# A change to a kernel

A Trainium2 kernel in raw Bass. Each change is traced through the code before it is run; then its result is given, and at the end why.

## The inputs

From the reference program:

~~~python
D_MODEL = 2048
BATCH = 1
SEQ = 512
DEPTH = 1
CHUNK = 64
SSM_WIDTH = D_MODEL // 2
SSM_GROUP = 16
N_SSM_GROUPS = SSM_WIDTH // SSM_GROUP
SSM_STATE = 64
DT_MIN = 1e-3
DT_MAX = 1e-1
HEAD_DIM = 64
N_HEADS = (D_MODEL // 2) // HEAD_DIM
N_KV_HEADS = max(1, N_HEADS // 8)
Q_PER_KV = N_HEADS // N_KV_HEADS
ATTN_WIDTH = N_HEADS * HEAD_DIM
KV_WIDTH = N_KV_HEADS * HEAD_DIM
WINDOW = 128
WINDOW_CHUNKS = WINDOW // CHUNK
KEY_BLOCK = WINDOW_CHUNKS * CHUNK
D_FF = -(-8 * D_MODEL // (3 * 256)) * 256
OFF_U = 0
OFF_Q = OFF_U + SSM_WIDTH
OFF_K = OFF_Q + ATTN_WIDTH
OFF_V = OFF_K + KV_WIDTH
OFF_GA = OFF_V + KV_WIDTH
OFF_GB = OFF_GA + D_MODEL
IN_WIDTH = OFF_GB + D_MODEL
RMS_EPS = 1e-6
NEG_INF = -1e30
kernel_name = 'hybrid_s5_swa_sink_chunk_encoder'
_drawn_inputs = setup_inputs
def setup_inputs(seed: int = 0) -> dict:
    key = jax.random.key(seed)
    ks = jax.random.split(key, 24)
    f32 = jnp.float32
    def nrm(k, shape, scale):
        return jax.random.normal(k, shape, f32) * scale
    nl, g, p, c = DEPTH, N_SSM_GROUPS, SSM_STATE, SSM_GROUP
    n_idx = jnp.arange(p, dtype=f32)
    return {
        'x': nrm(ks[0], (BATCH, SEQ, D_MODEL), 1.0),
        'norm1_g': 1.0 + nrm(ks[1], (nl, D_MODEL), 0.01),
        'w_in': nrm(ks[2], (nl, D_MODEL, IN_WIDTH), D_MODEL ** -0.5),
        'lam_re': -0.5 + nrm(ks[3], (nl, g, p), 0.01),
        'lam_im': math.pi * n_idx + nrm(ks[4], (nl, g, p), 0.01),
        'log_dt': jax.random.uniform(ks[5], (nl, g), f32, math.log(DT_MIN), math.log(DT_MAX)),
        'b_re': nrm(ks[6], (nl, g, p, c), c ** -0.5),
        'b_im': nrm(ks[7], (nl, g, p, c), c ** -0.5),
        'c_re': nrm(ks[8], (nl, g, c, p), p ** -0.5),
        'c_im': nrm(ks[9], (nl, g, c, p), p ** -0.5),
        'd_skip': nrm(ks[10], (nl, g, c), 1.0),
        'w_glu': nrm(ks[11], (nl, SSM_WIDTH, SSM_WIDTH), SSM_WIDTH ** -0.5),
        'b_glu': nrm(ks[12], (nl, SSM_WIDTH), 0.01),
        'sinks': nrm(ks[13], (nl, N_HEADS), 1.0),
        'w_a': nrm(ks[14], (nl, SSM_WIDTH, D_MODEL), SSM_WIDTH ** -0.5),
        'w_b': nrm(ks[15], (nl, ATTN_WIDTH, D_MODEL), ATTN_WIDTH ** -0.5),
        'w_o': nrm(ks[16], (nl, D_MODEL, D_MODEL), D_MODEL ** -0.5),
        'norm2_g': 1.0 + nrm(ks[17], (nl, D_MODEL), 0.01),
        'w_gate': nrm(ks[18], (nl, D_MODEL, D_FF), D_MODEL ** -0.5),
        'w_up': nrm(ks[19], (nl, D_MODEL, D_FF), D_MODEL ** -0.5),
        'w_down': nrm(ks[20], (nl, D_FF, D_MODEL), D_FF ** -0.5),
        'normf_g': 1.0 + nrm(ks[21], (D_MODEL,), 0.01),
    }
def setup_inputs(seed=0):
    import zlib
    import numpy as np
    out = dict(_drawn_inputs(seed))
    spreads = {}
    factors = {'norm1_g': 8.0,
     'lam_re': 64.0,
     'b_re': 2.934,
     'b_im': 2.974,
     'c_re': 2.954,
     'c_im': 2.958,
     'b_glu': 60.434,
     'sinks': 3.484,
     'norm2_g': 31.38,
     'normf_g': 30.548}
    for name, (base, spread) in spreads.items():
        noise = np.random.default_rng([zlib.crc32(name.encode()), seed]).standard_normal(out[name].shape)
        drawn = base * np.exp(spread * noise) if base else spread * noise
        out[name] = __import__('jax').numpy.asarray(drawn.astype(out[name].dtype))
    for name, factor in factors.items():
        out[name] = (out[name] * factor).astype(out[name].dtype)
    return out
~~~

## The kernel

This version passes the check below. Parts that the changes do not touch are left out, as marked.

~~~python
import math
from contextlib import ExitStack
import numpy as np
import concourse.bass as bass
from concourse import mybir
F32 = mybir.dt.float32
F32R = mybir.dt.float32r
ACT = mybir.ActivationFunctionType
ALU = mybir.AluOpType
AX = mybir.AxisListType
P = 128
D = 2048
T = 512
TT = T // P
KT = D // P
HALF = 1024
HT = HALF // P
IN_W = 6400
OFF_Q, OFF_K, OFF_V, OFF_GATE = 1024, 2048, 2176, 2304
DFF = 5632
UNIT = KT * P
NG, GC, NS = 64, 16, 64
L = 8
# ... lines 24 to 31 stand in the diff
DK = [4, 4, 3]
NB = D // 512
EPS = 1e-6
NEG = -1e30
GELU_C = math.sqrt(2.0 / math.pi)
# ... lines 37 to 40 left out
U_GATE = 18
U_GLU = 50
U_AB = 54
U_O = 70
U_FF = 86
FB_UNITS = 2 * FT + NB * len(DK)
U_END = U_FF + FB * FB_UNITS
class Chain:
    def __init__(self, eng, sem):
        self.eng, self.sem, self.base, self.n, self.saved = eng, sem, 0, 0, []
    def __call__(self, ins):
        ins.then_inc(self.sem, 1)
        self.n += 1
        self.eng.wait_ge(self.sem, self.base + self.n)
    def enter(self, j, per):
        self.saved.append(self.base + self.n)
        self.base, self.n = self.saved[-1] + j * per, 0
    def leave(self, times, per):
        assert self.n == per, (self.n, per)
        self.base, self.n = self.saved.pop() + times * per, 0
def build(nc, x, norm1_g, w_in, lam_re, lam_im, log_dt, b_re, b_im, c_re, c_im, d_skip, w_glu, b_glu,
# ... lines 62 to 64 left out
    with ctx:
        base = -(-nc.sbuf_base // 32) * 32
        end = nc.sbuf_usable_end
        def at(name, shape, kb, dt=F32):
            off = base + int(kb * 1024)
            assert off + 4 * int(np.prod(shape[1:])) <= end, name
            return nc.alloc_sbuf_tensor_at(name, shape, dt, offset=off)
        def sem(name):
            return ctx.enter_context(nc.semaphore(name))
        raw = at("raw", [P, 2, UNIT], 0)
        w_hi = at("w_hi", [P, 2, UNIT], 16, F32R)
        w_lo = at("w_lo", [P, 2, UNIT], 32, F32R)
        act_hi = at("act_hi", [P, KT, T], 48, F32R)
        act_lo = at("act_lo", [P, KT, T], 80, F32R)
        ident = at("ident", [P, P], 112)
        vec_t = at("vec_t", [P, 48], 112.5)
        b_half = at("b_half", [P, HT], 112.6875)
        stat = at("stat", [P, 4, TT], 112.71875)
        sink = at("sink", [P, PAIRS], 112.78125)
        sink_raw = at("sink_raw", [P, 2 * PAIRS], 112.9375)
        row_max = at("row_max", [P, PAIRS], 112.8125)
        neg_max = at("neg_max", [P, PAIRS], 112.84375)
# ... lines 87 to 94 stand in the diff
        q_t = at("q_t", [P, PAIRS, T], A)
        cout = at("cout", [P, 2, GB, L + 1, GC], A + 16)
        tmp = at("tmp", [P, GB * (L + 1) * GC], A + 25)
        bb_pad = at("bb_pad", [P, 2, GB, 2 * GC], A + 29.5)
# ... lines 99 to 105 left out
        state = at("state", [P, M, 2, GP], A + 32)
        b_sb = at("b_sb", [P, 2, GP, GC], A + 48)
        c_sb = at("c_sb", [P, 2, GP, GC], A + 52)
# ... lines 109 to 114 stand in the diff
        dt_r = at("dt_r", [GP, 2], A + 92)
        bin_t = at("bin_t", [P, 2, GB, P], A + 60)
        k_row = at("k_row", [GP, GB, KPAD], A + 68)
        u2 = at("u2", [P, 2 * GB, M], A + 76)
        u_p = at("u_p", [P, 2, L, M], A + 80)
        b_in = at("b_in", [P, 2, GB, L, GC], A + 84)
# ... lines 121 to 124 left out
        cy = at("cy", [P, 2, GB, P], A + 64)
        toe = at("toe", [P, 2 * GB, P], A + 72)
        u2y = at("u2y", [P, 2 * GB, M], A + 80)
        y_sb = at("y_sb", [P, 2, GB, M], A + 84)
        st_c = at("st_c", [P, 2, GB, M], A + 88)
# ... lines 130 to 133 left out
        zz = at("zz", [P, HT, T], A + 64)
        y_in = at("y_in", [P, 2, T], A + 80)
        u_in = at("u_in", [P, 2, T], A + 84)
        g_v = at("g_v", [P, 2, T], A + 88)
# ... lines 138 to 145 left out
        bank = [ctx.enter_context(nc.psum_tensor(f"bank{i}", [P, 512], F32)) for i in range(8)]
# ... lines 147 to 149 left out
        units_done = sem("units_done")
        read_out = sem("read_out")
# ... lines 152 to 163 left out
        powers_ready = sem("powers_ready")
        tab_c, tab_b = sem("tab_c"), sem("tab_b")
        bint_done, bint_ready = sem("bint_done"), sem("bint_ready")
        k_done, krow_ready, krow_zero = sem("k_done"), sem("krow_ready"), sem("krow_zero")
        u_stored, u2_here, tab_stored = sem("u_stored"), sem("u2_here"), sem("tab_stored")
# ... lines 169 to 174 left out
        ytab_here, st_staged = sem("ytab_here"), sem("st_staged")
        y_done, y_ev, y_stored = sem("y_done"), sem("y_ev"), sem("y_stored")
        yin_here = [sem("yin_here0"), sem("yin_here1")]
        y_arg, y_tanh, zz_ready = sem("y_arg"), sem("y_tanh"), sem("zz_ready")
        zhi_ready, zlo_ready = sem("zhi_ready"), sem("zlo_ready")
# ... lines 180 to 193 left out
        win_v, glu_v, wa_v, wb_v = k_rows(w_in), k_rows(w_glu), k_rows(w_a), k_rows(w_b)
# ... lines 195 to 197 left out
        def slot(tile, p, width):
            return tile[:, p, :].rearrange("p (k n) -> p k n", n=width)
        def arrived(q, p):
            return 16 * q + 16
        block = ctx.enter_context(nc.Block())
        def apart(eng):
            eng.wait_ge(vec_ready, 1)
        @block.sync
        def _(sp):
            for t in range(TT):
                sp.dma_start(xt[:, t, :], x_v[:, t, :]).then_inc(x_here[t], 16)
            def load(u, p, src, dst, first=False):
                if not first:
                    sp.wait_ge(lo_ready, u - 1)
                sp.dma_start(dst, src).then_inc(raw_here[p], 16)
            def load_in(b, first=False):
                cols = [b * P, b * P + NBLK * P, b * (2 * P) + OFF_Q, b * (2 * P) + (OFF_Q + P)]
                for i, c in enumerate(cols):
                    load(4 * b + i, i % 2, win_v[:, :, bass.ds(c, P)], slot(raw, i % 2, P), first=first and i < 2)
            load_in(0, True)
            with sp.Fori(1, NBLK) as b:
# ... lines 219 to 228 stand in the diff
                for i in range(2):
                    cols = bass.ds(j * (2 * P) + i * P, P)
                    load(U_AB + 2 * j + i, i, wa_v[:, :, cols], slot(raw, i, P)[:, 0:HT])
                    sp.dma_start(slot(raw, i, P)[:, HT:KT], wb_v[:, :, cols]).then_inc(raw_here[i], 16)
            with sp.Fori(0, NB) as n:
# ... lines 234 to 247 left out
            sp.wait_ge(out_st, 16 * TT)
        @block.gpsimd
        def _(pool):
# ... lines 251 to 262 left out
            for i, w in enumerate((c_re, c_im)):
                for h in range(2):
                    pool.dma_start(par[:, 2 + i].rearrange("g a (c h p) -> g (a c) h p", h=2, p=NS)[:, :, h],
                                   w[0, GP * h:GP * h + GP]).then_inc(par_here, 16)
            pool.wait_ge(par_out, 4)
            pool.memset(k_row[:, :, 0:7 * GC], 0.0).then_inc(krow_zero, 1)
            with pool.Fori(0, NBLK) as b:
                for i in range(2):
                    pool.wait_ge(read_out, 4 * b + (i + 3))
# ... lines 272 to 278 stand in the diff
                                   u_s[b, :, L - 1 - r, :].rearrange("(j c) m -> c j m", c=GC)).then_inc(u2_here, 16)
                pool.wait_ge(tab_c, b + 1)
                apart(pool)
                pool.dma_start(cout_s[b].rearrange("p r g (l c) -> p (r g) (l c)", c=GC),
                               cout[:, :, :, 1:, :].rearrange("p r g l c -> p (r g) (l c)")).then_inc(tab_stored, 16)
                pool.wait_ge(krow_ready, 2 * b + 2)
                apart(pool)
                for h in range(2):
# ... lines 287 to 328 stand in the diff
            for i in range(2):
                for e in range(2):
                    pool.dma_start(gate_in[:, i, e, :], gate_s[16 * e + i]).then_inc(gin_here[i], 16)
            with pool.Fori(1, 8) as j:
# ... lines 333 to 337 left out
            pool.wait_ge(units_done, 2 + U_O)
# ... lines 339 to 342 left out
        def _(act):
            run = nc.scalar.activation
            def hi(q, p, here, n=UNIT):
                act.wait_ge(raw_here[p], here)
                act.wait_ge(units_done, 2 * q + (p + 1))
                run(w_hi[:, p, 0:n], raw[:, p, 0:n], ACT.Copy).then_inc(hi_ready, 1)
            def unit_done(q, p):
                act.wait_ge(units_done, 2 * q + (p + 3))
            def norm(src, dst, g0, c):
# ... lines 352 to 357 left out
                for t in (0, 1):
                    run(dst[:, t, :], src[:, t, :], ACT.Copy, scale=stat[:, 3, t:t + 1]).then_inc(xn_ready, 1)
# ... lines 360 to 363 left out
            def roots(c):
                act.wait_ge(var_ready, c + 1)
                run(stat[:, 2, :], stat[:, 1, :], ACT.Sqrt).then_inc(root_ready, 1)
                act.wait_ge(rstd_ready, c + 1)
            act.wait_ge(dt_here, 48)
            run(dt_r[:, :], dt_r[:, :], ACT.Exp).then_inc(dt_exp, 1)
            act.wait_ge(mag_arg, 1)
            run(lam[:, 2], lam[:, 2], ACT.Exp).then_inc(mag_ready, 1)
            act.wait_ge(ang_ready, 1)
            run(lam[:, 5], lam[:, 4], ACT.Sin, scale=0.5)
            run(lam[:, 6], lam[:, 4], ACT.Sin).then_inc(sin_ready, 1)
            act.wait_ge(vec_ready, 1)
            run(b_half[:, :], vec_t[:, 40:48], ACT.Copy, scale=0.5).then_inc(read_out, 2)
            norm(xt, xt, 0, 0)
            hi(0, 0, arrived(0, 0))
            def mixer_inputs(b, first):
                def step(i):
                    hi(2 * b + (i + 1) // 2, (i + 1) % 2, arrived(2 * b + (i + 1) // 2, 0))
                    unit_done(2 * b + i // 2, i % 2)
                for i in range(2):
# ... lines 384 to 389 stand in the diff
                        bank[2 + e][:, :].rearrange("p (g w) -> p g w", w=P), ACT.Copy).then_inc(bint_ready, 1)
                act.wait_ge(k_done, b + 1)
                if first:
                    act.wait_ge(krow_zero, 1)
                else:
                    act.wait_ge(tab_stored, 48 * b)
# ... lines 396 to 409 stand in the diff
            hi(8, 1, arrived(8, 1))
            unit_done(8, 0)
            act.wait_ge(pads, 1)
            run(k_pad[0:64, 0, CH:], bank[0][0:64, :], ACT.Copy).then_inc(kv_ev, 1)
            run(k_pad[64:P, 1, CH:], bank[0][64:P, :], ACT.Copy).then_inc(read_out, 1)
            act.wait_ge(kv_ev, 1)
            act.wait_ge(read_out, U_KV + 3)
            act.dma_start(k_pad[64:P, 0, CH:], k_pad[0:64, 0, CH:]).then_inc(kv_dup, 16)
            act.dma_start(k_pad[0:64, 1, CH:], k_pad[64:P, 1, CH:]).then_inc(kv_dup, 16)
            act.dma_start(bias[:, :, :], alibi_c[:, :, :]).then_inc(bias_here, 16)
# ... lines 420 to 435 stand in the diff
                act.wait_ge(neg_ready, n + 1)
                for j in range(PAIRS):
                    run(prob[:, j, :], score[:, j, :], ACT.Exp, bias=neg_max[:, j:j + 1], accum_out=den[:, j:j + 1])
                run(sink_e[:, :], sink_e[:, :], ACT.Exp).then_inc(exps, 1)
                gate(1)
                if y is not None:
                    y_part(y, 0)
                gate(2)
                for e in range(2):
                    act.wait_ge(pt_done, 2 * n + (e + 1))
                    run(prob_t[:, 4 * e:4 * e + 4, :], bank[4 + e][:, :].rearrange("p (j w) -> p j w", w=P), ACT.Copy
                        ).then_inc(pt_ready, 1)
                if y is not None:
                    y_part(y, 1)
                    act.wait_ge(y_ev, 2 * y + 2)
                    for t in range(L):
                        act.dma_start(y_s[y, :, t, :].rearrange("(j c) m -> c j m", c=GC),
                                      y_sb[16 * t:16 * t + 16].rearrange("p h g m -> p (h g) m")
                                      ).then_inc(y_stored, 16)
                gate(3)
            def y_part(b, h):
# ... lines 457 to 481 stand in the diff
                    if i > 0:
                        act.wait_ge(yalo_ready, n - 1)
                    run(g_v[:, e, :], bank[2 * e + i % 2][:, :], ACT.Tanh, scale=0.5, bias=b_half[:, n:n + 1]
                        ).then_inc(read_out if e else glu_t, 1)
                for e in range(2):
                    n = 2 * i + e
                    act.wait_ge(glu_m, n + 1)
                    run(ya_hi[:, n, :], g_v[:, e, :], ACT.Copy, scale=0.25).then_inc(yahi_ready, 1)
            def merge(j, last=False):
                q = U_AB // 2 + j
                for i in range(2):
# ... lines 493 to 499 left out
                    run(act_hi[:, 2 * j + i, :], mrg[:, i, :], ACT.Copy, scale=0.5).then_inc(mhi_ready, 1)
# ... lines 501 to 544 left out
        def _(dve):
            v = nc.vector
            own = Chain(dve, dve_own)
            def lo(u, p, n=UNIT):
                dve.wait_ge(hi_ready, u + 1)
                v.tensor_tensor(w_lo[:, p, 0:n], raw[:, p, 0:n], w_hi[:, p, 0:n].bitcast(F32), ALU.subtract
                                ).then_inc(lo_ready, 1)
# ... lines 552 to 571 left out
            for h in range(2):
                ins = v.tensor_scalar(lam[:, 2, h], lam[:, 0, h], dt_r[:, h:h + 1], None, ALU.mult)
# ... lines 574 to 591 left out
            for out_, (i0, i1), (i2, i3), op in ((10, (3, 0), (9, 1), ALU.add), (11, (9, 0), (3, 1), ALU.subtract)):
# ... lines 593 to 595 left out
                ins = v.tensor_tensor(lam[:, out_], lam[:, 7], lam[:, 12], ALU.mult)
# ... lines 597 to 605 left out
            for i in range(4):
                dst = (b_sb if i < 2 else c_sb)[:, i % 2]
# ... lines 608 to 617 left out
            def times(dst, n, xs, ys):
# ... lines 619 to 624 left out
                own(v.tensor_tensor(part(dst, 0), part(xs, 0), one(0), ALU.mult))
                own(v.tensor_tensor(part(dst, 0), part(dst, 0), t, ALU.subtract))
                own(v.tensor_tensor(t, part(xs, 1), one(0), ALU.mult))
                own(v.tensor_tensor(part(dst, 1), part(xs, 0), one(1), ALU.mult))
                own(v.tensor_tensor(part(dst, 1), part(dst, 1), t, ALU.add))
            times(2, 1, 1, 1)
# ... lines 631 to 639 stand in the diff
            t0 = tmp[:, 0:GP * GC].rearrange("p (g c) -> p g c", c=GC)
            t1 = tmp[:, GP * GC:2 * GP * GC].rearrange("p (g c) -> p g c", c=GC)
            own(v.tensor_tensor(t0, b_sb[:, 0], f_im, ALU.mult))
# ... lines 643 to 648 left out
            def tables(b, first):
                def blk(tile, r):
                    return tile[:, r, bass.ds(b * GB, GB), :]
                def pw(r, l0, n):
                    return powers[:, l0:l0 + n, r, bass.ds(b * GB, GB)].rearrange("p l g -> p g l")
                def product(out_, a, ar, pr, n, l0):
                    shape = [P, GB, n, GC]
                    return v.tensor_tensor(out_, blk(a, ar).unsqueeze(2).to_broadcast(shape),
# ... lines 657 to 663 stand in the diff
                    rows = slice(64 * h, 64 * h + 64)
                    for r in range(2):
                        v.tensor_copy(bb_pad[rows, r, :, GC * h:GC * h + GC], b_sb[rows, r, bass.ds(b * GB, GB), :])
                ct = tmp[:, :].rearrange("p (g l c) -> p g l c", l=L + 1, c=GC)
                own(product(ct, c_sb, 1, 1, L + 1, 0))
# ... lines 669 to 672 left out
                v.scalar_tensor_tensor(cout[:, 1].rearrange("p g l c -> p (g l c)"),
                                       cout[:, 1].rearrange("p g l c -> p (g l c)"), -1.0, tmp[:, :],
                                       ALU.mult, ALU.subtract).then_inc(tab_c, 1)
# ... lines 676 to 683 left out
                v.tensor_tensor(b_in[:, 1], b_in[:, 1], bt, ALU.add).then_inc(tab_b, 1)
# ... lines 685 to 692 left out
            dve.wait_ge(units_done, 2 + U_KV)
            dve.wait_ge(tab_stored, 16 * 3 * NBLK)
            v.memset(v_t[:, 0:CH], 0.0)
            v.memset(k_pad[:, :, 0:CH], 0.0).then_inc(pads, 1)
            lo(U_KV + 2, 0)
# ... lines 698 to 709 stand in the diff
                                        bank[2 + e][:, :].rearrange("p (j w) -> p j w", w=KEYS),
                                        bias[:, 4 * e:4 * e + 4, :], ALU.add))
                if first:
                    own(v.memset(score[:, :, 0:CH], NEG))
                own(v.tensor_reduce(row_max[:, :], score[:, :, :], AX.X, ALU.max))
# ... lines 715 to 767 stand in the diff
                        dve.wait_ge(glu_t, i + 1)
                    else:
                        dve.wait_ge(read_out, u + 3)
                    v.scalar_tensor_tensor(g_v[:, e, :], g_v[:, e, :], 1.0, zz[:, n, :], ALU.add, ALU.mult
                                           ).then_inc(glu_m, 1)
                for e in range(2):
                    n = 2 * i + e
                    dve.wait_ge(yahi_ready, n + 1)
                    v.scalar_tensor_tensor(ya_lo[:, n, :], g_v[:, e, :], 0.25, ya_hi[:, n, :].bitcast(F32),
                                           ALU.mult, ALU.subtract).then_inc(yalo_ready, 1)
            with dve.Fori(0, 8) as j:
                own.enter(j, 2)
                for i in range(2):
# ... lines 781 to 783 left out
                    dve.wait_ge(units_done, u + 3)
                    own(v.scalar_tensor_tensor(mrg[:, i, :], gate_in[:, i, 0, :], 1.0, bank[i][:, :],
                                               ALU.add, ALU.mult))
                    v.scalar_tensor_tensor(gate_in[:, i, 1, :], gate_in[:, i, 1, :], 1.0, bank[2 + i][:, :],
                                           ALU.add, ALU.mult).then_inc(read_out, 1)
                    dve.wait_ge(read_out, u + 3)
                    v.tensor_tensor(mrg[:, i, :], mrg[:, i, :], gate_in[:, i, 1, :], ALU.add).then_inc(mrg_ready, 1)
# ... lines 791 to 813 left out
            def ff_block(f, last=False):
                u0 = f * FB_UNITS + U_FF
# ... lines 816 to 852 left out
        def _(pe):
# ... lines 854 to 860 left out
            def tile_unit(u, p, out_):
                unit_here(u)
                for k in range(KT):
                    ins = three(out_, slot(w_hi, p, P)[:, k], slot(w_lo, p, P)[:, k], act_hi[:, k], act_lo[:, k],
                                k == 0, k == KT - 1)
                ins.then_inc(units_done, 1)
            def in_unit(u, p):
                pe.wait_ge(read_out, u + 1)
                tile_unit(u, p, bank[p][:, :])
            def norm(src, c):
                pe.wait_ge(xn_ready, TT * (c + 1))
                for k in range(KT):
# ... lines 873 to 876 left out
                    for t in range(TT):
                        ins = nc.tensor.transpose(bank[k % 8][:, t * P:(t + 1) * P], src[:, t, k * P:(k + 1) * P],
                                                  ident[:, :])
                    ins.then_inc(tr_done, 1)
            pe.wait_ge(const_here, 96)
            nc.tensor.transpose(bank[7][:, 0:48], vec_raw[:, :], ident[0:48, 0:48]).then_inc(units_done, 2)
            pe.wait_ge(par_here, 96)
            for i in range(4):
                for c in range(GC):
                    if i < 2:
                        src = par[:, i].rearrange("g h (p c) -> g (h p) c", c=GC)[:, :, c]
                    else:
                        src = par[:, i].rearrange("g a n -> g (a n)")[:, c * P:(c + 1) * P]
                    ins = nc.tensor.transpose(bank[i][:, c * GP:(c + 1) * GP], src, ident[0:GP, 0:GP])
            ins.then_inc(par_t, 1)
# ... lines 892 to 895 left out
            for i in range(4):
                ins = nc.tensor.transpose(bank[2][:, i * GP:(i + 1) * GP],
                                          lam[:, 8 + i].rearrange("g h p -> g (h p)"), ident[0:GP, 0:GP])
            ins.then_inc(par_t, 1)
# ... lines 900 to 905 stand in the diff
                        ins = nc.tensor.transpose(bank[2 + e][:, g * P:(g + 1) * P],
                                                  b_in[:, e // 2, 4 * (e % 2) + g].rearrange("p l c -> p (l c)"),
                                                  ident[:, :])
                    ins.then_inc(bint_done, 1)
                for g in range(GB):
                    for r in range(2):
# ... lines 912 to 918 stand in the diff
                    for g in range(GB):
                        for r in range(2):
# ... lines 921 to 927 stand in the diff
                u0 = 4 * n + U_GATE
                in_unit(u0, 0)
                pe.wait_ge(staged, n + 1)
                nc.tensor.transpose(bank[6][:, 0:P], v_ct[:, :], ident[:, :])
                for j in range(PAIRS):
                    for e in range(2):
                        rows = slice(64 * e, 64 * e + 64)
                        ins = mm(bank[2 + j // 4][rows, (j % 4) * KEYS:(j % 4 + 1) * KEYS], q_c[rows, j, :],
                                 k_c[rows, j // 4, :], start=True, stop=True)
                ins.then_inc(scores_done, 1)
                in_unit(u0 + 1, 1)
                if y is not None:
                    y_part(y, 0)
                in_unit(u0 + 2, 0)
                pe.wait_ge(prob_ready, n + 1)
                for j in range(PAIRS):
                    ins = nc.tensor.transpose(bank[4 + j // 4][:, (j % 4) * P:(j % 4 + 1) * P], prob[:, j, :],
                                              ident[:, :])
                    if j % 4 == 3:
                        ins.then_inc(pt_done, 1)
                if y is not None:
                    y_part(y, 1)
                in_unit(u0 + 3, 1)
                pe.wait_ge(pt_ready, 2 * n + 2)
                pe.wait_ge(vc_ready, n + 1)
                for kv in range(2):
                    for e in range(2):
                        ins = mm(bank[6][64 * e:64 * e + 64, 256 * kv:256 * kv + 256], v_c[:, 64 * kv:64 * kv + 64],
                                 prob_t[:, 4 * kv:4 * kv + 4, 64 * e:64 * e + 64], start=True, stop=True)
                ins.then_inc(pv_done, 1)
            def y_part(b, h):
                if h == 0:
                    pe.wait_ge(ytab_here, 16 * 17 * b + 16 * 17)
# ... lines 961 to 964 left out
                for g in range(GB):
                    o = bank[7][:, g * M:(g + 1) * M]
                    mm(o, toe[:, GB * h + g, :], u2y[:, GB * h + g, :], start=True, stop=False)
# ... lines 968 to 977 stand in the diff
                pe.wait_ge(read_out, u + 1)
                for k in range(HT):
                    if i == 0:
                        pe.wait_ge(zlo_ready, k + 1)
                    for e in range(2):
                        cols = slice(e * P, (e + 1) * P)
                        ins = three(bank[2 * e + p][:, :], slot(w_hi, p, 256)[:, k, cols],
                                    slot(w_lo, p, 256)[:, k, cols], act_hi[:, k], act_lo[:, k], k == 0, k == HT - 1)
                ins.then_inc(units_done, 1)
            pe.wait_ge(yblo_ready, 2)
            with pe.Fori(0, 8) as j:
                for i in range(2):
                    u = 2 * j + (U_AB + i)
                    unit_here(u)
                    pe.wait_ge(read_out, u + 1)
                    for e, (a_hi, a_lo) in ((1, (yb_hi, yb_lo)), (0, (ya_hi, ya_lo))):
                        if e == 0:
                            pe.wait_ge(yalo_ready, HT)
                        for k in range(HT):
                            ins = three(bank[2 * e + i][:, :], slot(w_hi, i, P)[:, HT * e + k],
                                        slot(w_lo, i, P)[:, HT * e + k], a_hi[:, k], a_lo[:, k], k == 0, k == HT - 1)
                    ins.then_inc(units_done, 1)
            def tok_unit(u, p, kt0, kn, s_hi, s_lo, first, last, w):
                unit_here(u)
                for t in range(TT):
                    if first:
                        pe.wait_ge(tok_free, w + (t + 1))
                    for k in range(kn):
                        toks = slice(t * P, (t + 1) * P)
                        ins = three(bank[4 + t][:, :], s_hi[:, kt0 + k, toks], s_lo[:, kt0 + k, toks],
# ... lines 1008 to 1019 left out
            with pe.Fori(0, FB) as f:
                u0 = f * FB_UNITS + U_FF
# ... lines 1022 to 1040 left out
    return np.ascontiguousarray(b.transpose(1, 2, 0, 3).reshape(P, PAIRS, KEYS), dtype=np.float32)
# ... lines 1042 to 1049 left out
    for n, shape in (("u_s", (NBLK, 2 * P, L, M)), ("cout_s", (NBLK, P, 2, GB, P)),
                     ("kp_s", (NBLK, GC, 2, GB, KPAD)), ("y_s", (NBLK, 2 * P, L, M)), ("gate_s", (32, P, T))):
# ... lines 1052 to 1056 left out
~~~

## The check

Each version is built for the chip and then run in the instruction-level simulator with its race detector on. The run must end, and the outputs must be finite and agree with the reference within bounds. A version can fail by a data race, a semaphore race, a deadlock, NaN or inf, wrong values, a read of memory that it has not written, or a refusal by the build. The simulator fills memory that was never written with NaN and refuses most reads of bytes that still belong to an earlier tile.

## Change 1, to the kernel above

~~~diff
--- before.py
+++ after.py
@@ -24,8 +24,10 @@
 M = T // L
 GP = NG // 2
 GB = 8
+SCAN = 7
 NBLK = GP // GB
 NCH, CH = 8, 64
+CH_Y, CH_Z = 2, 6
 PAIRS, HD = 8, 64
 KEYS = 128
 FB, FT = 4, 11
@@ -87,8 +89,7 @@
         den = at("den", [P, PAIRS], 112.875)
         sink_e = at("sink_e", [P, PAIRS], 112.90625)
         vec_raw = at("vec_raw", [48, P], 113)
-        ar8 = at("ar8", [P, 2, GP], 113.5)
-        ai8 = at("ai8", [P, 2, GP], 113.75)
+        a8 = at("a8", [P, 2, 2, GP], 113.5)
         A = 114
         xt = at("xt", [P, TT, D], A)
         x1 = at("x1", [P, TT, D], A)
@@ -109,6 +110,7 @@
         powers = at("powers", [P, L + 1, 2, GP], A + 56)
         ab_f = at("ab_f", [P, 4, GP], A + 58.25)
         p_tmp = at("p_tmp", [P, 5, GP], A + 58.75)
+        sc_w = at("sc_w", [P, SCAN + 1, 2, GP], A + 88)
         sc_t = at("sc_t", [P, 2, 2, GP], A + 90)
         par = at("par", [GP, 4, 2, NS * GC], A + 60)
         lam = at("lam", [GP, 16, 2, NS], A + 32)
@@ -219,10 +221,27 @@
                 load_in(b)
             load(U_KV, 0, win_v[:, :, OFF_K:OFF_K + P], slot(raw, 0, P))
             load(U_KV + 1, 1, win_v[:, :, OFF_V:OFF_V + P], slot(raw, 1, P))
-            with sp.Fori(0, 16) as j:
-                for i in range(2):
-                    load(U_GATE + 2 * j + i, i, win_v[:, :, bass.ds(j * (2 * P) + (OFF_GATE + i * P), P)],
-                         slot(raw, i, P))
+            def load_gates(n, y=None):
+                for i in range(4):
+                    load(4 * n + (U_GATE + i), i % 2, win_v[:, :, bass.ds(n * (4 * P) + (OFF_GATE + i * P), P)],
+                         slot(raw, i % 2, P))
+                    if y is not None and i == 1:
+                        sp.wait_ge(units_done, 4 * n + (2 + U_GATE - 1))
+                        sp.dma_start(cy[:, :, :, :], cout_s[y]).then_inc(ytab_here, 16)
+                        for r in range(L):
+                            sp.dma_start(toe[16 * r:16 * r + 16],
+                                         kp_s[y, :, :, :, 16 * r:16 * r + P].rearrange("c h g w -> c (h g) w")
+                                         ).then_inc(ytab_here, 16)
+                            sp.dma_start(u2y[16 * r:16 * r + 16, :, :],
+                                         u_s[y, :, L - 1 - r, :].rearrange("(j c) m -> c j m", c=GC)
+                                         ).then_inc(ytab_here, 16)
+            with sp.Fori(0, CH_Y) as n:
+                load_gates(n)
+            sp.wait_ge(tab_stored, 16 * 3 * NBLK)
+            with sp.Fori(CH_Y, CH_Z) as n:
+                load_gates(n, y=n - CH_Y)
+            with sp.Fori(CH_Z, NCH) as n:
+                load_gates(n)
             for i in range(4):
                 load(U_GLU + i, i % 2, glu_v[:, :, i * 256:(i + 1) * 256], slot(raw, i % 2, 256))
             with sp.Fori(0, 8) as j:
@@ -272,7 +291,7 @@
                     apart(pool)
                     pool.dma_start(u_s[b, i * P:(i + 1) * P], u_p[:, i]).then_inc(u_stored, 16)
                 pool.wait_ge(u_stored, 32 * b + 32)
-                pool.wait_ge(units_done, 4 * b + 2)
+                pool.wait_ge(units_done, 4 * b + 3)
                 apart(pool)
                 for r in range(L):
                     pool.dma_start(u2[16 * r:16 * r + 16, :, :],
@@ -287,42 +306,29 @@
                     pool.dma_start(kp_s[b, :, h], k_row[16 * h:16 * h + 16]).then_inc(tab_stored, 16)
             pool.wait_ge(state_in, 2 * NBLK)
             pool.wait_ge(powers_ready, 1)
-            with pool.Fori(0, M - 1) as m:
-                own.enter(m, 3)
-                prev, cur = state[:, m], state[:, m + 1]
-                pool.tensor_tensor(sc_t[:, 0], prev, ar8[:, :, :], ALU.mult)
-                own(pool.tensor_tensor(sc_t[:, 1], prev, ai8[:, :, :], ALU.mult))
-                own(pool.tensor_tensor(sc_t[:, 0], sc_t[:, 0], sc_t[:, 1, ::-1, :], ALU.add))
+            own(pool.tensor_copy(sc_w[:, 0], state[:, 0]))
+            with pool.Fori(0, (M - 1) // SCAN) as m:
+                own.enter(m, 3 * SCAN + 3)
+                own(pool.tensor_copy(sc_w[:, 1:], state[:, bass.ds(m * SCAN + 1, SCAN)]))
+                for i in range(SCAN):
+                    prev, cur = sc_w[:, i], sc_w[:, i + 1]
+                    own(pool.tensor_tensor(sc_t[:, :], prev.unsqueeze(1).to_broadcast([P, 2, 2, GP]), a8[:, :],
+                                           ALU.mult))
+                    own(pool.tensor_tensor(cur, cur, sc_t[:, 0], ALU.add))
+                    own(pool.tensor_tensor(cur, cur, sc_t[:, 1, ::-1, :], ALU.add))
                 apart(pool)
-                own(pool.tensor_tensor(cur, cur, sc_t[:, 0], ALU.add))
+                own(pool.tensor_copy(state[:, bass.ds(m * SCAN + 1, SCAN)], sc_w[:, 1:]))
+                own(pool.tensor_copy(sc_w[:, 0], sc_w[:, SCAN]))
+                own.leave((M - 1) // SCAN, 3 * SCAN + 3)
+            own(pool.memset(st_c[:, :, :, 0:1], 0.0))
+            with pool.Fori(0, NBLK) as b:
+                pool.wait_ge(units_done, 4 * b + (2 + U_GATE + 4 * CH_Y))
                 apart(pool)
-                own.leave(M - 1, 3)
-            own(pool.memset(st_c[:, :, :, 0:1], 0.0))
-            pool.wait_ge(tab_stored, 16 * 3 * NBLK)
-            with pool.Fori(0, NBLK) as b:
-                pool.wait_ge(units_done, 4 * b + (2 + U_GATE + 12))
-                apart(pool)
-                pool.dma_start(cy[:, :, :, :], cout_s[b]).then_inc(ytab_here, 16)
-                for r in range(L):
-                    pool.dma_start(toe[16 * r:16 * r + 16],
-                                   kp_s[b, :, :, :, 16 * r:16 * r + P].rearrange("c h g w -> c (h g) w")
-                                   ).then_inc(ytab_here, 16)
-                    pool.dma_start(u2y[16 * r:16 * r + 16, :, :],
-                                   u_s[b, :, L - 1 - r, :].rearrange("(j c) m -> c j m", c=GC)).then_inc(ytab_here, 16)
                 for r in range(2):
                     pool.tensor_copy(st_c[:, r, :, 1:M],
                                      state[:, 0:M - 1, r, bass.ds(b * GB, GB)].rearrange("p m g -> p g m")
                                      ).then_inc(st_staged, 1)
                 pool.wait_ge(y_stored, 128 * b + 128)
-            pool.wait_ge(units_done, 2 + U_GLU)
-            for n in range(HT):
-                if n >= 2:
-                    pool.wait_ge(zz_ready, n - 1)
-                h, b = n // NBLK, n % NBLK
-                pool.dma_start(y_in[:, n % 2, :], y_s[b, h * P:(h + 1) * P].rearrange("c t m -> c (t m)")
-                               ).then_inc(yin_here[n % 2], 16)
-                pool.dma_start(u_in[:, n % 2, :], u_s[b, h * P:(h + 1) * P].rearrange("c t m -> c (t m)")
-                               ).then_inc(yin_here[n % 2], 16)
             pool.wait_ge(zz_ready, HT)
             for i in range(2):
                 pool.wait_ge(gate_st[i], 16 * 16)
@@ -384,6 +390,8 @@
                     step(i)
                     run(u_p[:, i].rearrange("p s m -> p m s"), bank[i][:, :].rearrange("p (m s) -> p m s", s=L),
                         ACT.Copy).then_inc(read_out, 1)
+                step(2)
+                run(q_t[:, 2 * b, :], bank[0][:, :], ACT.Copy).then_inc(read_out, 1)
                 for e in range(4):
                     act.wait_ge(bint_done, 4 * b + (e + 1))
                     run(bin_t[:, e // 2, 4 * (e % 2):4 * (e % 2) + 4, :],
@@ -396,14 +404,12 @@
                 for e in range(2):
                     run(k_row[:, 4 * e:4 * e + 4, 7 * GC:], bank[6 + e][0:GP, :].rearrange("p (g w) -> p g w", w=P),
                         ACT.Copy).then_inc(krow_ready, 1)
-                step(2)
-                run(q_t[:, 2 * b, :], bank[0][:, :], ACT.Copy).then_inc(read_out, 1)
+                step(3)
+                run(q_t[:, 2 * b + 1, :], bank[1][:, :], ACT.Copy).then_inc(read_out, 1)
                 act.wait_ge(x_done, b + 1)
                 for r in range(2):
                     run(state[:, :, r, bass.ds(b * GB, GB)].rearrange("p m g -> p g m"),
                         bank[2 + r][:, :].rearrange("p (g m) -> p g m", m=M), ACT.Copy).then_inc(state_in, 1)
-                step(3)
-                run(q_t[:, 2 * b + 1, :], bank[1][:, :], ACT.Copy).then_inc(read_out, 1)
             mixer_inputs(0, True)
             with act.Fori(1, NBLK) as b:
                 mixer_inputs(b, False)
@@ -420,16 +426,33 @@
             hi(9, 0, arrived(9, 0))
             unit_done(8, 1)
             run(v_t[:, CH:], bank[1][:, :], ACT.Copy).then_inc(read_out, 1)
-            def gates(n, first=False, y=None):
+            def load_y(t):
+                h, b = t // NBLK, t % NBLK
+                if t == 0:
+                    act.wait_ge(y_stored, 16 * L * NBLK)
+                elif t >= 2:
+                    act.wait_ge(zz_ready, t - 1)
+                for dst, src in ((y_in, y_s), (u_in, u_s)):
+                    act.dma_start(dst[:, t % 2, :], src[b, h * P:(h + 1) * P].rearrange("c t m -> c (t m)")
+                                  ).then_inc(yin_here[t % 2], 16)
+            def gates(n, first=False, y=None, z=None):
                 q0 = 2 * n + U_GATE // 2
                 def gate(i):
                     hi(q0 + (i + 1) // 2, (i + 1) % 2, arrived(q0 + (i + 1) // 2, 0))
+                    if z is not None:
+                        if z + i == 0:
+                            load_y(0)
+                        if z + i + 1 < HT:
+                            load_y(z + i + 1)
                     unit_done(q0 + i // 2, i % 2)
                     if not (first and i < 2):
                         act.wait_ge(gate_st[i % 2], 32 * n + 16 * (i // 2))
                     run(gate_o[:, i % 2, :], bank[i % 2][:, :], ACT.Tanh, scale=0.5).then_inc(read_out, 1)
                     act.wait_ge(read_out, 4 * n + (U_GATE + i + 3))
                     act.dma_start(gate_s[4 * n + i], gate_o[:, i % 2, :]).then_inc(gate_st[i % 2], 16)
+                    if z is not None:
+                        act.wait_ge(y_arg, z + i + 1)
+                        run(g_v[:, i % 2, :], g_v[:, i % 2, :], ACT.Tanh, scale=GELU_C).then_inc(y_tanh, 1)
                 gate(0)
                 act.wait_ge(scores_done, n + 1)
                 run(v_c[:, :], bank[6][:, 0:P], ACT.Copy).then_inc(vc_ready, 1)
@@ -457,25 +480,25 @@
                 act.wait_ge(y_done, 2 * b + (h + 1))
                 run(y_sb[:, h], bank[7][:, :].rearrange("p (g m) -> p g m", m=M), ACT.Copy).then_inc(y_ev, 1)
             gates(0, first=True)
-            with act.Fori(1, 4) as n:
+            with act.Fori(1, CH_Y) as n:
                 gates(n)
-            with act.Fori(4, 8) as n:
-                gates(n, y=n - 4)
+            with act.Fori(CH_Y, CH_Z) as n:
+                gates(n, y=n - CH_Y)
+            for n in range(CH_Z, NCH):
+                gates(n, z=4 * (n - CH_Z))
+            for n in range(HT):
+                act.wait_ge(zz_ready, n + 1)
+                run(act_hi[:, n, :], zz[:, n, :], ACT.Copy, scale=0.5).then_inc(zhi_ready, 1)
+            hi(U_GLU // 2, 1, arrived(U_GLU // 2, 1))
             act.wait_ge(yb_ready, NCH)
             for e in range(2):
                 run(yb_hi[:, 4 * e:4 * e + 4, :], q_t[:, 4 * e:4 * e + 4, :], ACT.Copy).then_inc(ybhi_ready, 1)
-            for n in range(HT + 1):
-                if n < HT:
-                    act.wait_ge(y_arg, n + 1)
-                    run(g_v[:, n % 2, :], g_v[:, n % 2, :], ACT.Tanh, scale=GELU_C).then_inc(y_tanh, 1)
-                if n > 0:
-                    act.wait_ge(zz_ready, n)
-                    run(act_hi[:, n - 1, :], zz[:, n - 1, :], ACT.Copy, scale=0.5).then_inc(zhi_ready, 1)
             for i in range(2):
                 act.wait_ge(gate_st[i], 16 * 16)
             for i in range(4):
                 u = U_GLU + i
-                hi((u + 1) // 2, (u + 1) % 2, arrived((u + 1) // 2, 0) + (16 if u + 1 == U_AB else 0))
+                if i > 0:
+                    hi((u + 1) // 2, (u + 1) % 2, arrived((u + 1) // 2, 0) + (16 if u + 1 == U_AB else 0))
                 unit_done(u // 2, u % 2)
                 for e in range(2):
                     n = 2 * i + e
@@ -631,9 +654,9 @@
             times(3, 2, 1, 2)
             times(5, 4, 1, 4)
             for r in range(2):
-                v.tensor_copy(ar8[:, r], powers[:, L, 0, :])
-            v.tensor_scalar(ai8[:, 1], powers[:, L, 1, :], -1.0, None, ALU.mult)
-            v.tensor_copy(ai8[:, 0], powers[:, L, 1, :]).then_inc(powers_ready, 1)
+                v.tensor_copy(a8[:, 0, r], powers[:, L, 0, :])
+            v.tensor_scalar(a8[:, 1, 1], powers[:, L, 1, :], -1.0, None, ALU.mult)
+            v.tensor_copy(a8[:, 1, 0], powers[:, L, 1, :]).then_inc(powers_ready, 1)
             bshape = [P, GP, GC]
             f_re = ab_f[:, 2, :].unsqueeze(2).to_broadcast(bshape)
             f_im = ab_f[:, 3, :].unsqueeze(2).to_broadcast(bshape)
@@ -657,7 +680,7 @@
                                            pw(pr, l0, n).unsqueeze(3).to_broadcast(shape), ALU.mult)
                 lo(4 * b + 1, 1)
                 if not first:
-                    dve.wait_ge(units_done, 4 * b + 2)
+                    dve.wait_ge(k_done, b)
                     dve.wait_ge(tab_stored, 48 * b)
                     apart(dve)
                 for h in range(2):
@@ -698,12 +721,33 @@
             dve.wait_ge(bias_here, 16)
             dve.wait_ge(kv_dup, 32)
             dve.wait_ge(read_out, U_GATE + 2)
-            def attend(n, first=False):
+            def gelu_arg(t):
+                i = t % 2
+                dve.wait_ge(yin_here[i], 32 * (t // 2 + 1))
+                own(v.scalar_tensor_tensor(y_in[:, i, :], u_in[:, i, :], vec_t[:, 32 + t:33 + t], y_in[:, i, :],
+                                           ALU.mult, ALU.add))
+                own(v.tensor_tensor(g_v[:, i, :], y_in[:, i, :], y_in[:, i, :], ALU.mult))
+                own(v.tensor_scalar(g_v[:, i, :], g_v[:, i, :], 0.044715, 1.0, ALU.mult, ALU.add))
+                v.tensor_tensor(g_v[:, i, :], g_v[:, i, :], y_in[:, i, :], ALU.mult).then_inc(y_arg, 1)
+            def gelu(t):
+                i = t % 2
+                dve.wait_ge(y_tanh, t + 1)
+                v.scalar_tensor_tensor(zz[:, t, :].rearrange("p (m t) -> p t m", t=L),
+                                       g_v[:, i, :].rearrange("p (t m) -> p t m", t=L), 1.0,
+                                       y_in[:, i, :].rearrange("p (t m) -> p t m", t=L), ALU.add, ALU.mult
+                                       ).then_inc(zz_ready, 1)
+            def attend(n, first=False, z=None):
                 u0 = 4 * n + U_GATE
+                def lo_gelu(i):
+                    lo(u0 + i + 1, (i + 1) % 2)
+                    if z is not None:
+                        if i > 0:
+                            gelu(z + i - 1)
+                        gelu_arg(z + i)
                 v.tensor_scalar(q_c[:, :, :], q_t[:, :, bass.ds(n * CH, CH)], HD ** -0.5, None, ALU.mult)
                 v.tensor_copy(k_c[:, :, :], k_pad[:, :, bass.ds(n * CH, KEYS)])
                 v.tensor_copy(v_ct[:, :], v_t[:, bass.ds(n * CH, KEYS)]).then_inc(staged, 1)
-                lo(u0 + 1, 1)
+                lo_gelu(0)
                 dve.wait_ge(scores_done, n + 1)
                 for e in range(2):
                     own(v.tensor_tensor(score[:, 4 * e:4 * e + 4, :],
@@ -715,53 +759,42 @@
                 own(v.tensor_tensor(row_max[:, :], row_max[:, :], sink[:, :], ALU.max))
                 own(v.tensor_tensor(sink_e[:, :], sink[:, :], row_max[:, :], ALU.subtract))
                 v.tensor_scalar(neg_max[:, :], row_max[:, :], -1.0, None, ALU.mult).then_inc(neg_ready, 1)
-                lo(u0 + 2, 0)
+                lo_gelu(1)
                 dve.wait_ge(exps, n + 1)
                 own(v.tensor_tensor(den[:, :], den[:, :], sink_e[:, :], ALU.add))
                 own(v.reciprocal(den[:, :], den[:, :]))
                 v.tensor_tensor(prob[:, :, :], prob[:, :, :], den[:, :].unsqueeze(2).to_broadcast([P, PAIRS, KEYS]),
                                 ALU.mult).then_inc(prob_ready, 1)
-                lo(u0 + 3, 1)
-                lo(u0 + 4, 0)
+                lo_gelu(2)
+                lo_gelu(3)
                 dve.wait_ge(pv_done, n + 1)
                 v.tensor_scalar(q_t[:, :, bass.ds(n * CH, CH)], bank[6][:, :].rearrange("p (j w) -> p j w", w=CH),
                                 1.0, None, ALU.mult).then_inc(yb_ready, 1)
+                if z is not None:
+                    gelu(z + 3)
             attend(0, True)
-            with dve.Fori(1, NCH) as n:
+            with dve.Fori(1, CH_Z) as n:
                 own.enter(n - 1, 7)
                 attend(n)
-                own.leave(NCH - 1, 7)
+                own.leave(CH_Z - 1, 7)
+            for n in range(CH_Z, NCH):
+                attend(n, z=4 * (n - CH_Z))
+            for n in range(HT):
+                dve.wait_ge(zhi_ready, n + 1)
+                v.scalar_tensor_tensor(act_lo[:, n, :], zz[:, n, :], 0.5, act_hi[:, n, :].bitcast(F32),
+                                       ALU.mult, ALU.subtract).then_inc(zlo_ready, 1)
+            lo(U_GLU + 1, 1)
             for e in range(2):
                 dve.wait_ge(ybhi_ready, e + 1)
                 part = slice(4 * e, 4 * e + 4)
                 v.tensor_tensor(yb_lo[:, part, :], q_t[:, part, :], yb_hi[:, part, :].bitcast(F32), ALU.subtract
                                 ).then_inc(yblo_ready, 1)
-            for n in range(HT + 2):
-                if n < HT:
-                    i = n % 2
-                    dve.wait_ge(yin_here[i], 32 * (n // 2 + 1))
-                    own(v.scalar_tensor_tensor(y_in[:, i, :], u_in[:, i, :], vec_t[:, 32 + n:33 + n], y_in[:, i, :],
-                                               ALU.mult, ALU.add))
-                    own(v.tensor_tensor(g_v[:, i, :], y_in[:, i, :], y_in[:, i, :], ALU.mult))
-                    own(v.tensor_scalar(g_v[:, i, :], g_v[:, i, :], 0.044715, 1.0, ALU.mult, ALU.add))
-                    v.tensor_tensor(g_v[:, i, :], g_v[:, i, :], y_in[:, i, :], ALU.mult).then_inc(y_arg, 1)
-                if 1 <= n <= HT:
-                    i = (n - 1) % 2
-                    dve.wait_ge(y_tanh, n)
-                    v.scalar_tensor_tensor(zz[:, n - 1, :].rearrange("p (m t) -> p t m", t=L),
-                                           g_v[:, i, :].rearrange("p (t m) -> p t m", t=L), 1.0,
-                                           y_in[:, i, :].rearrange("p (t m) -> p t m", t=L), ALU.add, ALU.mult
-                                           ).then_inc(zz_ready, 1)
-                if n >= 2:
-                    dve.wait_ge(zhi_ready, n - 1)
-                    v.scalar_tensor_tensor(act_lo[:, n - 2, :], zz[:, n - 2, :], 0.5,
-                                           act_hi[:, n - 2, :].bitcast(F32), ALU.mult, ALU.subtract
-                                           ).then_inc(zlo_ready, 1)
             for i in range(2):
                 dve.wait_ge(gate_st[i], 16 * 16)
             for i in range(4):
                 u = U_GLU + i
-                lo(u + 1, (u + 1) % 2)
+                if i > 0:
+                    lo(u + 1, (u + 1) % 2)
                 for e in range(2):
                     n = 2 * i + e
                     if e == 0:
@@ -900,6 +933,7 @@
             with pe.Fori(0, NBLK) as b:
                 for i in range(2):
                     in_unit(4 * b + i, i)
+                in_unit(4 * b + 2, 0)
                 pe.wait_ge(tab_b, b + 1)
                 for e in range(4):
                     for g in range(4):
@@ -912,7 +946,7 @@
                         ins = mm(bank[6 + g // 4][0:GP, (g % 4) * P:(g % 4 + 1) * P], bb_pad[:, r, g, :],
                                  cout[:, r, g, 0:L, :].rearrange("p l c -> p (l c)"), start=r == 0, stop=r == 1)
                 ins.then_inc(k_done, 1)
-                in_unit(4 * b + 2, 0)
+                in_unit(4 * b + 3, 1)
                 pe.wait_ge(bint_ready, 4 * b + 4)
                 pe.wait_ge(u2_here, 128 * b + 128)
                 for h in range(2):
@@ -921,7 +955,6 @@
                             ins = mm(bank[2 + r][64 * h:64 * h + 64, g * M:(g + 1) * M],
                                      bin_t[:, r, g, 64 * h:64 * h + 64], u2[:, GB * h + g, :], start=True, stop=True)
                 ins.then_inc(x_done, 1)
-                in_unit(4 * b + 3, 1)
             in_unit(U_KV, 0)
             in_unit(U_KV + 1, 1)
             def gates(n, y=None):
@@ -968,10 +1001,12 @@
                     mm(o, cy[rows, 0, g, :], st_c[rows, 0, g, :], start=False, stop=False)
                     ins = mm(o, cy[rows, 1, g, :], st_c[rows, 1, g, :], start=False, stop=True)
                 ins.then_inc(y_done, 1)
-            with pe.Fori(0, 4) as n:
+            with pe.Fori(0, CH_Y) as n:
                 gates(n)
-            with pe.Fori(4, 8) as n:
-                gates(n, y=n - 4)
+            with pe.Fori(CH_Y, CH_Z) as n:
+                gates(n, y=n - CH_Y)
+            with pe.Fori(CH_Z, NCH) as n:
+                gates(n)
             for i in range(4):
                 u, p = U_GLU + i, i % 2
                 unit_here(u)
~~~

### Trace

1. Hunks in order.
- Constants: `SCAN = 7`, `CH_Y, CH_Z = 2, 6`.
- `ar8`, `ai8` become `a8` at 113.5; `sc_w` is added at A+88.
- SP: gate loads become `load_gates`; the `cy`, `toe`, `u2y` loads move here from Pool, with a new wait on `units_done`.
- Pool: the `u2` wait becomes `4 * b + 3`; the scan runs in groups of 7; table and `y_in`/`u_in` DMAs are removed.
- ACT mixer: units 2 and 3 move earlier. ACT gates: `load_y` and the GELU tanh join chunks 6 and 7; `act_hi` copies and one `hi` are reordered.
- DVE: `a8` writes; `k_done` wait in `tables`; GELU split into `gelu_arg` and `gelu`.
- PE: mixer units reordered; y chunks become 2 to 5.

2. Space. `a8` is 2·2·32·4 = 512 B, from 113.5 to 114, exactly the two old tiles. `sc_w` is 8·2·32·4 = 2048 B, A+88 to A+90, ending where `sc_t` starts. It lies over `b_in` (A+84 to A+92) and `st_c`/`g_v` (A+88 to A+92). Could the scan write while `b_in` is read? Pool first waits `state_in, 2 * NBLK`, and ACT makes the last of those after the last `x_done`, which follows the transposes of `b_in` on PE. It closes. `st_c` is written by Pool itself after `own`.

3. Scan. (64−1)//7 = 9 trips, states 1..7, 29..35 in trip 4, and 57..63 in the last. Own counts per trip: 1 + 21 + 2 = 24 = `3 * SCAN + 3`. The copy before the loop makes the base 1. Signs: `a8[:, 1, 0]` is im and `a8[:, 1, 1]` is −im; after `::-1` the real part gains −im·prev_im and the imaginary part gains im·prev_re, as with `ai8`. Each dependent step waits through `own`. Every operand is SBUF and lane-wise, which GpSimd may take.

4. Mixer reorder. `u2` for block b may be refilled when x of b−1 has finished. `units_done` starts at 2, so completion of unit u gives u+3. The wait `4 * b + 3` is unit 4b, which PE issues after x of b−1; the old 4b+2 would be unit 4b−1, now before x. The new value is right.
Banks 2 and 3: are transposes of block b able to overwrite x of b−1 before evacuation? `in_unit(4 * b + 2, 0)` waits `read_out` 4b+3, the evacuation of unit 4b, and ACT makes that after both state copies of b−1. It closes. `bin_t` is rewritten by ACT after `x_done`. Banks 6 and 7 are evacuated before `step(3)`, and next written far later.

5. `tables` waits `k_done, b`: k matmuls of block b−1 finished, and transposes of `b_in` precede them on PE. So `bb_pad` and `b_in` are free, and `cout` is too with the next wait, `tab_stored, 48 * b`. No cycle: block b−1's `k_done` needs only block b−1's tables.

6. The moved table loads. SP in chunk n issues loads for units 4n+18 and 4n+19, then
`sp.wait_ge(units_done, 4 * n + (2 + U_GATE - 1))`, which is 4n+19, then writes `cy`, `toe` and `u2y` for y = n−2.
First trip n=2: the value is 27, unit 24. The previous users are mixer tiles; `tab_stored, 16 * 3 * NBLK` covers `k_row`, and `bin_t` and `u2` were last read by x of block 3. Nothing is lost here.
Trip n=3: the value is 31, unit 28. Chunk 2 owns units 26, 27, 28, 29 and consumes y=0. What does completion of unit 28 prove?

7. PE order in `gates` for chunk 2: unit 26, scores, unit 27, `y_part(y, 0)`, `in_unit(u0 + 2, 0)` (unit 28), prob transposes, `y_part(y, 1)`, `in_unit(u0 + 3, 1)` (unit 29). `y_part(0, 1)` reads `toe[:, GB * h + g, :]`, `u2y[:, GB * h + g, :]`, `cy[rows, 0, g, :]`. It stands after unit 28 and before unit 29. So 31 proves that `y_part(0, 0)` is past, but not `y_part(0, 1)`. Only 32 would prove that.

8. Does another SP wait supply the order? The load before the DMAs, unit 31, waits `lo_ready, u - 1` = 30, that is, `lo` of unit 29. DVE makes it in `lo_gelu(2)` of chunk 2, after `prob_ready`. Its `hi` is in ACT's `gate(2)`, and waits for unit 27; that comes before ACT's `y_part(y, 1)`. Thus SP can pass both waits while PE is still in the prob transposes or in `y_part(0, 1)`. SP's chain from unit 31 contains neither `y_done`, `y_ev` nor `y_stored`.
In the replaced code Pool held the same DMAs behind `pool.wait_ge(y_stored, 128 * b + 128)` of the preceding block, which implied both halves. Pool kept that wait for `st_c`, but SP does not have it.

9. Could PE hold SP from the other side? PE waits `ytab_here` only in `h == 0`, at 272·b+272, satisfied for b=0 by the first 17 DMAs. Lines 961 to 964 are left out, but a wait on PE there cannot delay SP's issue unless SP waits on something of PE's after it, and SP's printed waits do not. The DMA of y=1 therefore writes `cy`, `toe` and `u2y` with nothing ordering it after the reads of y=0's second half. The same holds at n=4 and n=5: 35 is unit 32 and 39 is unit 36, each the third unit of the chunk before.

10. Is the semaphore count itself sound? `ytab_here` gets 17·16 = 272 per block. The next batch starts after unit u0+2, hence after PE's wait for the former batch. This is a memory overlap and not a count mixture.

11. GELU in chunks 6 and 7. `load_y(0)` waits `y_stored, 16 * L * NBLK` = 512, so `y_sb`, `cy`, `toe`, `st_c` under `u_in`, `zz`, `g_v` are free. `load_y(t)` for t≥2 waits `zz_ready, t - 1`, so the same-parity `y_in` is consumed. Deadlock? In gate(0) of chunk 7 ACT wants zz 4, made by `gelu(3)` at the end of `attend(6)`, which needs `pv_done` 7 and `y_tanh` 4, both reachable from chunk 6 alone. In chunk 6 gate(2), `load_y(3)` wants zz 2, from `gelu(1)` in `lo_gelu(2)`, after tanh 2 in gate(1). It runs on.

12. Tail. `act_hi` is rewritten once `zz_ready` counts up; early counts could arrive during chunk 7, but ACT reaches the copies only after gate(3) of chunk 7, which waits for unit 49, the last reader. `gate(3)` also does `hi` for unit 50, then the explicit `hi` takes 51, and the loop skips i=0. DVE mirrors that with `lo(U_GLU + 1, 1)`. The order holds.

13. Weighing. The scan, mixer reorder and GELU pipeline close. The SP wait is one unit short: from n=3 the table DMAs are unordered against the second y half's matmuls. No other wait repairs it on any schedule, and a happens-before detector meets it before any output comparison. The forecast is a data race on `cy`, `toe` or `u2y`; wrong values would only be a later result of it.

Verdict before the run: it fails with a data race (chance of passing: 7 in 100).

### Result

The version failed with a data race.

~~~text
RaceCondition: Single-core race (core 0)
WRITE(cy_99) without proper synchronization with prior op READ(cy_99) which is PE instruction #1890, but this WRITE is only synchronized with PE instructions through #1880. The current op is SDMA packets on HWDGE queue of SP (qSPDynamicHW) engines 0,1,2,3,4,5,6,7,8,9,10,11,12,13,14,15 (#53 on engine 0).
Prior Instruction I-4232 :  PE Matmult out=[dt.float32@bank7_set:[[512, 128], [1, 64]]] in=[dt.float32@st_c_103_set+65536:[[1024, 64], [1, 64]], dt.float32@cy_99_set+131072:[[2048, 64], [1, 128]]] start_tensor_calc=False stop_tensor_calc=False tile_size=(64, 128) tile_position=(64, 0) 
Current Instruction I-256 :  SP DMACopy out=[dt.float32@cy_99_set:[[2048, 128], [1, 2048]], R64[SP_bcreg0_lo:SP_bcreg0_hi]] in=[dt.float32@cout_s_set:R[SP_tmp_254][[2048, 128], [1, 2048]], R64[SP_bcreg0_lo:SP_bcreg0_hi]] queue=qSPDynamicHW mode=Copy oob_is_err=True cce_op=AluOpType.bypass single_packet=False ant_dge_precooked=True  update:S[ytab_here]+=16
~~~

## Trying a fix

Steps 7 and 8 found this fault: the SP queue's `cy` write against PE #1890, a `cy`/`st_c` matmul at rows 64, so the second half. Only PE through #1880 is ordered. The wait must name the preceding chunk's fourth unit, `4 * n + (2 + U_GATE)`; no other printed wait shares the slip.

~~~diff
--- before.py
+++ after.py
@@ -227,5 +227,5 @@
                          slot(raw, i % 2, P))
                     if y is not None and i == 1:
-                        sp.wait_ge(units_done, 4 * n + (2 + U_GATE - 1))
+                        sp.wait_ge(units_done, 4 * n + (2 + U_GATE))
                         sp.dma_start(cy[:, :, :, :], cout_s[y]).then_inc(ytab_here, 16)
                         for r in range(L):
~~~

At n=3 the wait becomes 32, unit 29, which PE issues after `y_part(0, 1)`; so all three tables are free. At n=2 it is 28, unit 25. Neither unit needs a load that SP issues after the wait, so no cycle appears. `ytab_here` still gets 272 per block and no space changes. The remaining risk is a second fault in the GELU pipeline of chunks 6 and 7 or in left-out lines, which the first race hid. Chance of passing: 88 in 100.

The patched version passed the check.

The check passed, in simulation only; no chip ran it. The patch cures the fault: each refill now waits for a unit that PE issues after the second half. It gives up the overlap of the refill with that unit; a wait on `y_done` before the refill could stop at the reads. The try's "rows 64, so the second half" rests on the definition of `rows` in `y_part`, which is left out.

## Why change 1 failed

The deciding rule is in the code and on the Trainium skill's architecture page: engines run in parallel and meet only through semaphores. A wait on PE's progress therefore orders SP behind what PE issued up to that unit, and nothing after it. Before the change, `y_stored, 128 * b + 128` held these loads on Pool. A chip could therefore read mixed tables too; that is not run.

The trace in hindsight. One sentence of step 8 is false as worded: on ACT the `hi` of unit 29 in `gate(2)` comes after `y_part(0, 0)`, which waits for `y_done` 1, so SP's chain does contain `y_done` for the first half, though nothing of the second; its conclusion stands. Steps 6 to 8 decided it: their 27 and 31, with step 9's 35 and 39, recount to units 24, 28, 32 and 36. The message confirms the pair on `cy`; `toe` and `u2y` share the same wait but it does not name them. Step 9 reasons past left-out lines 961 to 964; this is sound for `y_part(0, 1)`, since the SP waits before these DMAs need nothing that PE runs from there on. For `y_part(0, 0)` its "SP's printed waits do not" is false: the same lines come before unit 28, which SP waits for. The failing run, stopped at the race, did not test the closings of steps 11 and 12; the patched version ran to the end with them in place and passed, and no second fault showed.

To carry over. When buffer loads move to another queue, check that the waits before them on the new queue, directly or through other engines, cover the last reader of the previous contents: find the exact instruction behind the semaphore value and see which reads the consumer issues after it.
